# A change to a kernel

A Trainium2 kernel in raw Bass. Each change is traced through the code before it is run; then its result is given, and at the end why.

## The inputs

From the reference program:

~~~python
D_MODEL = 1024
BATCH = 1
SEQ = 256
DEPTH = 2
HEAD_DIM = 64
HEADS_PER_GROUP = 4
GROUP_WIDTH = HEADS_PER_GROUP * HEAD_DIM
N_MIXERS = 4
D_MIX = N_MIXERS * GROUP_WIDTH
MLA_Q_RANK = 192
MLA_KV_RANK = 128
MLA_NOPE_DIM = HEAD_DIM
MLA_ROPE_DIM = 32
MLA_V_DIM = HEAD_DIM
ROPE_THETA = 10000.0
Q_BLOCK = 128
MOBA_BLOCK = 256
MOBA_TOPK = 3
MOBA_Q_CHUNK = 32
CONV_WIDTH = 31
NUM_BUCKETS = 32
MAX_DISTANCE = 1024
NORM_EPS = 1e-6
COLS_MLA = MLA_Q_RANK + MLA_KV_RANK + MLA_ROPE_DIM
COLS_SB = 3 * GROUP_WIDTH
COLS_MOBA = 3 * GROUP_WIDTH
COLS_CONV = 2 * GROUP_WIDTH
COLS_GATE = D_MIX
D_IN_PROJ = COLS_MLA + COLS_SB + COLS_MOBA + COLS_CONV + COLS_GATE
SPLITS = [COLS_MLA, COLS_MLA + COLS_SB, COLS_MLA + COLS_SB + COLS_MOBA,
          COLS_MLA + COLS_SB + COLS_MOBA + COLS_CONV]
CHUNK = 64
N_MIXERS_2 = 2
GLA_HEADS = 4
GLA_DK = D_MODEL // 2
GLA_DV = D_MODEL
GLA_DK_HEAD = GLA_DK // GLA_HEADS
GLA_DV_HEAD = GLA_DV // GLA_HEADS
GLA_GATE_RANK = 16
MAX_REL = 128
def setup_inputs(seed=0):
    out = dict(first_inputs(seed))
    for name, value in second_inputs(seed + 1).items():
        if name != "x":
            out[name + "_2"] = value
    return out
def setup_inputs(seed=0):
    import zlib
    import numpy as np
    out = dict(_drawn_inputs(seed))
    spreads = {}
    factors = {'mla_q_norm_g': 5.222,
     'mla_kv_norm_g': 2.984,
     'conv_ln_b': 3.386,
     'gla_b_gk_2': 7.111,
     'gla_g_norm_2': 23.59,
     'att_b_in_2': 7.52,
     'att_rel_bias_2': 5.903}
    for name, (base, spread) in spreads.items():
        noise = np.random.default_rng([zlib.crc32(name.encode()), seed]).standard_normal(out[name].shape)
        drawn = base * np.exp(spread * noise) if base else spread * noise
        out[name] = __import__('jax').numpy.asarray(drawn.astype(out[name].dtype))
    for name, factor in factors.items():
        out[name] = (out[name] * factor).astype(out[name].dtype)
    return out
~~~

## The kernel

This version passes the check below. Parts that the changes do not touch are left out, as marked.

~~~python
from contextlib import ExitStack
import math
import concourse.bass as bass
from concourse import mybir
import numpy as np
F32 = mybir.dt.float32
U32 = mybir.dt.uint32
I32 = mybir.dt.int32
ALU = mybir.AluOpType
ACT = mybir.ActivationFunctionType
P = 128
S = 256
NT = S // P
D = 1024
KC = D // P
DEPTH = 2
EPS = 1e-6
ROOT_GUESS = 0x5F3759DF
H = 4
# ... lines 20 to 29 left out
UNIT = 2048
SLOTS = 6
# ... lines 32 to 39 left out
(U_MLA0, U_MLA1, U_CA, U_CG, U_BQ, U_BK, U_V0, U_V1, U_CQ, U_CK, U_G0, U_G1, U_G2, U_G3,
 U_O0, U_O1, U_O2, U_O3) = W_AT
# ... lines 42 to 52 left out
ALPHA = (2.0 * DEPTH) ** 0.25
LN_EPS = 1e-5
ATT_H = 16
GROUPS = 16
B_ADA, B_LNG, B_LNB, B_GN, B_QK = 0, 64, 88, 112, 120
NCOLB = 136
ARENA = 21104
AG = 9
NG = 16 + AG
N_GLA = DEPTH * U1
N_FF0 = N_GLA + NG
# ... lines 64 to 74 stand in the diff
        self.sem, self.per = sem, per
    def at(self, layer, k):
        return layer * self.per + k if self.per else k
class Chain:
    def __init__(self, eng, sem):
        self.eng, self.sem, self.n = eng, sem, 0
    def do(self, ins):
        ins.then_inc(self.sem, 1)
        self.n += 1
    def pass_waits(self):
        self.eng.sem_inc(self.sem, 1)
        self.n += 1
    def sync(self, back=0):
        self.eng.wait_ge(self.sem, self.n - back)
def build(nc, x, units, cols, small, post_g, consts, onehot, rel_bias, ccol, crow_in, colb_in, ada_rows,
          ln_rows, low_in, gk_in, att_line, v_row, out):
    with ExitStack() as ctx:
# ... lines 92 to 97 left out
        psum = ctx.enter_context(nc.psum_tensor("bank", [P, 8 * 512], F32))
        bank = [psum[:, 512 * i:512 * (i + 1)] for i in range(8)]
        G, A = bank[:4], bank[4:]
# ... lines 101 to 106 left out
        raw = sb("raw", [P, SLOTS, UNIT])
        xt = sb("xt", [P, NT, D])
# ... lines 109 to 111 left out
        yT = sb("yT", [P, KC, S])
        ada = sb("ada", [P, 2 * D])
        acc = sb("acc", [P, DEPTH, 4 * KC])
# ... lines 115 to 143 left out
        bst = sb("bst", [P, NT, 12])
        bag = sb("bag", [P, NT, 2])
        eps, eps_x = sb("eps", [P, 1]), sb("eps_x", [P, 1])
        pre = sb("pre", [P, DEPTH, KC])
        ssx, ssy, ybias, yneg = sb("ssx", [P, NT]), sb("ssy", [P, 2 * NT]), sb("ybias", [P, NT]), sb("yneg", [P, NT])
        root, neg, inv, err, rst = (sb(n, [P, NT]) for n in ("root", "neg", "inv", "err", "rst"))
# ... lines 150 to 193 left out
        at = views()
        at(NCOL + NSMALL + D + H * S)
        mu_cn, ct_qn = at(NT * MLA_IN + NT * (QR + KVR)), at(3 * S + NT * H * QD)
        OUT_W = DEPTH * [[[lbeta[:, 0:D], nl[:, 0:D], flat3(qT), flat3(kT)],
                 [flat4(qkB), flat4(qkC), mu_cn[:, 0:D], ct_qn[:, 0:D]]]]
        OUT_D = DEPTH * [[[b.rearrange("p (k n) -> p k n", k=2) for b in (
# ... lines 200 to 202 left out
        OUT_S = [ct_qn[:, D:D + 512], flat4(kn)[:, 0:512], flat3(th), flat4(va)]
        view2 = views()
        gate_row = view2(3, D)
# ... lines 206 to 208 left out
        ytmp = view2(NT, D)
# ... lines 210 to 212 left out
        state = view3(3, H, S)
        la, las = (state[:, i].rearrange("p h s -> p (h s)").rearrange("p (t d) -> p t d", t=NT) for i in range(2))
        cum = state[:, 2]
        epos, eneg, eend = view3(H, S), view3(H, S), view3(H, S)
        qf, qb, kf, kb, ke = (view3(H, S) for _ in range(5))
        ken = view3(NT, H, P)
        vg = yT.rearrange("p k s -> p (k s)").rearrange("p (t d) -> p t d", t=NT)
        att = view3(H, NT, P)
# ... lines 221 to 236 left out
        used = [sem(f"used{i}") for i in range(SLOTS)]
# ... lines 238 to 277 left out
        y_ready = event("y_ready", 5)
        conv_ready = event("conv_ready", 2)
        cvp_ready = event("cvp_ready", 3)
# ... lines 281 to 288 left out
        modc_used, coef_ready, gate_used = event("modc_used", 2), event("coef_ready", 2), event("gate_used", 2)
        tp_ready = event("tp_ready", 4)
        y_part, eps_ready = sem("y_part"), sem("eps_ready")
        var_ready, root_ready = event("var_ready", NT), event("root_ready", NT)
# ... lines 293 to 299 left out
        og_psum, og_sq, og_ready, ogp_ready, yg_ready = (sem(n) for n in (
            "og_psum", "og_sq", "og_ready", "ogp_ready", "yg_ready"))
# ... lines 302 to 306 left out
        GATE_ROW = {(0, 0): 0, (0, 1): 1, (1, 0): 0, (1, 1): 2}
        wsum = yT[:].rearrange("p a b -> p (a b)").rearrange("p (i n) -> p i n", i=4)
        wsum_last = gateT[:].rearrange("p a b -> p (a b)").rearrange("p (i n) -> p i n", i=4)
        usum = [b[:].rearrange("p a b -> p (a b)").rearrange("p (i k n) -> p i k n", i=4, k=4) for b in (ytmp, gateT)]
        SB = G + A[1:4]
        OUT_PARTS = ((0, slice(0, D)), (1, slice(0, 512)), (1, slice(512, D)))
# ... lines 313 to 315 left out
        asum = [b.rearrange("p (i k n) -> p i k n", i=4, k=4) for b in (
            arena[:, stay:stay + UNIT], gateT[:].rearrange("p a b -> p (a b)"), ytmp[:].rearrange("p a b -> p (a b)"))]
# ... lines 318 to 322 left out
        MIX_SUMS = [four(flat((ytmp, gateT)[u % 2])) for u in range(7)]
        MIX_SUMS.append(four(state[:, 0:2].rearrange("p i h s -> p (i h s)")))
        MIX_BANKS = ((G[2], G[3]), (A[2], A[3]), (G[2], G[3]), (A[2], A[3]), (A[0], A[1]), (A[2], A[3]),
                     (G[0], G[1]), (G[2], G[3]))
        MIX_OUT = [[ke[:, 2 * u + c].rearrange("p (t n) -> p t n", t=NT) for c in range(2)] for u in range(2)]
        MIX_OUT += [[vg[:, :, S * u + c * P:S * u + (c + 1) * P] for c in range(2)] for u in range(4)]
        MIX_OUT += [[gateT[:, 2 * u + c].rearrange("p (t n) -> p t n", t=NT) for c in range(2)] for u in range(2)]
        mix_tmp = [b[:, 0:384].rearrange("p (i n) -> p i n", i=3) for b in (
            ken.rearrange("p t h d -> p (t h d)"), cum.rearrange("p h s -> p (h s)"))]
        msum_ready, mtsum_ready, mix_drained = (sem(n) for n in ("msum_ready", "mtsum_ready", "mix_drained"))
        w_gated, sum_ready, dev_ready = (sem(n) for n in ("w_gated", "sum_ready", "dev_ready"))
        sx, nmean = sb("sx", [P, 2 * NT]), sb("nmean", [P, NT])
# ... lines 335 to 341 stand in the diff
            eng.wait_ge(landed[n % SLOTS], 16 * (turns + n // SLOTS + 1))
        def wait_used(eng, turns, n):
            eng.wait_ge(used[n % SLOTS], turns + n // SLOTS + 1)
        N_UNITS = units.shape[0]
        block = ctx.enter_context(nc.Block())
        @block.sync
        def _(sp):
            sp.dma_start(cact[:], ccol).then_inc(ccol_in, 16)
            sp.dma_start(xt[:, 0, :], x[0, 0:P, :]).then_inc(x_in[0], 16)
            sp.dma_start(ident, consts[:, K_ID:K_ID + P]).then_inc(ident_in, 16)
            sp.dma_start(xt[:, 1, :], x[0, P:S, :]).then_inc(x_in[1], 16)
            for s in range(SLOTS):
                sp.dma_start(raw[:, s, :], units[s, :, :]).then_inc(landed[s], 16)
# ... lines 355 to 358 left out
            with sp.Fori(1, N_UNITS // SLOTS) as i:
                for s in range(SLOTS):
                    sp.wait_ge(used[s], i)
                    sp.dma_start(raw[:, s, :], units[i * SLOTS + s, :, :]).then_inc(landed[s], 16)
            for i, (t, c) in enumerate(OUT_PARTS):
                sp.wait_ge(xu_ready.sem, xu_ready.at(3, i + 1))
                sp.dma_start(out[0, t * P:(t + 1) * P, c], xt[:, t, c]).then_inc(y_out, 16)
            sp.wait_ge(y_out, 16 * len(OUT_PARTS))
        @block.gpsimd
        def _(pool):
            ch = Chain(pool, pool_step)
            pool.memset(zeros[:], 0.0).then_inc(zeros_ready, 1)
            pool.memset(eps[:], LN_EPS).then_inc(eps_ready, 1)
            pool.memset(eps_x[:], EPS).then_inc(eps_ready, 1)
            pool.memset(relb[:], 1.0).then_inc(ones_ready, 1)
            for l in range(DEPTH):
# ... lines 375 to 397 left out
            for l in range(1, DEPTH):
                layer_vectors(l)
            pool.wait_ge(x_new.sem, 2 * DEPTH + 2)
            pool.dma_start(gate_row[:].rearrange("p r d -> p (r d)"), ada_rows[:, 0:3 * D].to_broadcast([P, 3 * D])).then_inc(row_in, 16)
            pool.dma_start(ln_row[:].rearrange("p g d -> p (g d)"), ln_rows[0, :, :].to_broadcast([P, 2 * D])).then_inc(lnrow_in, 16)
            pool.memset(low[0:32, :], 1.0).then_inc(low_ones, 1)
            pool.memset(att[:], 0.0).then_inc(att_zero, 1)
# ... lines 405 to 409 left out
            pool.dma_start(gate_row[:, 0, :], ada_rows[:, 3 * D:].to_broadcast([P, D])).then_inc(row_in, 16)
            pool.dma_start(vrow[:], v_row.to_broadcast([P, D])).then_inc(line2_in, 16)
            def quad_weights(u):
                n = N_ATT + 3 + u
                w = raw[:, n % SLOTS, :].rearrange("p (k n) -> p k n", k=KC)
# ... lines 415 to 420 left out
                ch.do(pool.tensor_tensor(d[:, 2], a[0][0], a[1][0], ALU.subtract))
                ch.sync(1)
                ch.do(pool.tensor_tensor(d[:, 1], d[:, 0], a[0][0], ALU.subtract))
                ch.sync()
                pool.tensor_tensor(d[:, 3], a[0][1], d[:, 1], ALU.subtract).then_inc(asum_ready, 1)
# ... lines 426 to 457 left out
            pool.wait_ge(gate_used.sem, 4)
            n = N_FF1 + 2 * GROUPS - 1
            wait_landed(pool, 0, n)
            for c in range(2):
                w = raw[:, n % SLOTS, c * D:(c + 1) * D]
                pool.tensor_tensor(w, w, gate_row[:, GATE_ROW[1, 1], :], ALU.mult).then_inc(w_gated, 1)
        @block.scalar
        def _(act):
# ... lines 466 to 483 left out
            def x_square(l, t):
                act.wait_ge(x_new.sem, x_new.at(l, t + 1))
                ch.do(act.activation(nl[:, 0:D], xt[:, t, :], ACT.Square, accum_out=ssx[:, t:t + 1]))
# ... lines 487 to 507 left out
            def root_of(s, t):
                act.wait_ge(var_ready.sem, var_ready.at(s, t + 1))
                act.activation(root[:, t:t + 1], bag[:, t, 1:2], ACT.Sqrt, bias=eps[:]).then_inc(root_ready.sem, 1)
# ... lines 511 to 521 left out
            act.wait_ge(pre_in, 16 * DEPTH)
            layer_input(0, 0)
            for l in range(DEPTH):
# ... lines 525 to 650 left out
            act.activation(epos[:], cum[:], ACT.Exp).then_inc(decay_ready, 1)
            act.activation(eneg[:], cum[:], ACT.Exp, scale=-1.0).then_inc(decay_ready, 1)
# ... lines 653 to 658 left out
            for t in range(NT):
                act.activation(ken[:, t].rearrange("p h d -> p (h d)"), G[2 + t][:], ACT.Copy).then_inc(ken_ready, 1)
            def gates(g0):
                for g in (g0, g0 + 1):
# ... lines 663 to 666 left out
                    else:
                        wait_used(act, 0, N_GLA + GW_AT[8 + g])
# ... lines 669 to 671 left out
            for g in range(2):
                act.activation(state[:, 0, 2 * g:2 * g + 2, :], G[g][:], ACT.Copy).then_inc(st0_ready, 1)
# ... lines 674 to 722 left out
        def _(dve):
# ... lines 724 to 738 left out
            def row_unit(n, before, i, dst):
                wait_landed(dve, 0, n)
                for c in range(2):
# ... lines 742 to 752 left out
                    else:
                        ins.then_inc(used[n % SLOTS], 1)
            def column_unit(n, dst):
                wait_landed(dve, 0, n)
                ch.pass_waits()
                for c in range(2):
# ... lines 759 to 763 left out
                    else:
                        ins.then_inc(used[n % SLOTS], 1)
# ... lines 766 to 799 left out
            def head_max(h0, j, banks, bias, scale, again=False):
# ... lines 801 to 804 left out
                ch.pass_waits()
# ... lines 806 to 821 left out
            def coefficients(s):
                lay, i = s // 2, s % 2
                c = slice(16 * i, 16 * (i + 1))
                wait_used(dve, 0, (A_AT[A1 - 1], U1 + A_AT[A1 - 1], ADA_1[19], ADA_1[19])[s])
# ... lines 826 to 850 left out
            def x_scale(l, t):
# ... lines 852 to 854 left out
                dve.tensor_scalar(xs[:, t, :], xt[:, t, :], rst[:, t:t + 1], None, ALU.mult).then_inc(xs_ready.sem, 1)
# ... lines 856 to 871 left out
            def out_weights(l, half, part):
                u, w = OUT_UNITS[l][2 * half:2 * half + 2], OUT_W[l][half]
                b = [[raw[:, u[h] % SLOTS, k * D:(k + 1) * D] for h in range(2)] for k in range(2)]
                if part == 0:
                    ch.do(dve.tensor_tensor(w[0], b[0][1], b[0][0], ALU.subtract))
                    ch.sync()
                    dve.tensor_tensor(w[1], b[1][1], w[0], ALU.subtract).then_inc(ow_ready.sem, 2)
                elif part == 1:
                    dve.wait_ge(ow_ready.sem, ow_ready.at(l, 4 * half + 2))
                    dve.tensor_tensor(w[3], w[1], b[1][0], ALU.subtract).then_inc(ow_ready.sem, 1)
                else:
                    dve.tensor_tensor(w[2], b[1][1], b[0][1], ALU.subtract).then_inc(ow_ready.sem, 1)
            def out_inputs(l, half):
                d = OUT_D[l][half]
                a = [[yT[:, 4 * half + 2 * k:4 * half + 2 * k + 2, t * P:(t + 1) * P] for k in range(2)] for t in range(NT)]
                ch.do(dve.tensor_tensor(d[0], a[1][0], a[1][1], ALU.add))
                ch.do(dve.tensor_tensor(d[2], a[0][0], a[1][0], ALU.subtract))
                ch.sync(1)
                ch.do(dve.tensor_tensor(d[1], d[0], a[0][0], ALU.subtract))
                ch.sync()
                dve.tensor_tensor(d[3], a[0][1], d[1], ALU.subtract).then_inc(oi_ready.sem, 1)
            def out_sum(l, k, dst, a, b):
                dve.wait_ge(op_ready.sem, op_ready.at(l, k))
                if b is None:
                    ch.do(dve.tensor_copy(dst, a))
                else:
                    ch.do(dve.tensor_tensor(dst, a, b, ALU.add))
                ch.sync()
            def out_told(l, k, i, a, b, op=ALU.add):
                dve.wait_ge(op_ready.sem, op_ready.at(l, k))
# ... lines 902 to 906 left out
            dve.wait_ge(pre_in, 16 * DEPTH)
            for l in range(DEPTH):
# ... lines 909 to 1004 left out
                for j in range(2 * H):
# ... lines 1006 to 1028 left out
                    if j == 1:
# ... lines 1030 to 1033 left out
                        ch.pass_waits()
# ... lines 1035 to 1037 left out
                        dve.tensor_scalar(ms[:, 0:2], bag[:, :, 1], EPS, None, ALU.add).then_inc(ms_ready.sem, 1)
                    if j == 3:
                        inv_root(2 * l + 2, 2)
                        for t in range(NT):
                            dve.tensor_scalar(cnat[:, t, :], G[2][:, t * GW:(t + 1) * GW], bag[:, t, 0:1],
                                              rs[:, t:t + 1], ALU.subtract, ALU.mult).then_inc(cnat_ready.sem, 1)
# ... lines 1044 to 1060 left out
                s0, s1, s2, s3 = OUT_S
# ... lines 1062 to 1082 left out
            def gate_rows(lay):
                dve.wait_ge(row_in, 16 * (lay + 1))
                for r, (g, h, b) in enumerate(zip((0, 0, 1, 1), (0, 1, 0, 1), ROWB[lay])):
                    dve.wait_ge(modr_psum.sem, modr_psum.at(lay, 1 + r // 3))
                    row = gate_row[:, GATE_ROW[lay, g], h * 512:(h + 1) * 512]
                    ins = dve.scalar_tensor_tensor(row, b[:], 1.0, row, ALU.add, ALU.add)
                    if r % 2:
                        ins.then_inc(gate_used.sem, 1)
                    else:
                        ch.do(ins)
            def ada_unit_1(n, idx):
                part, i = idx // 4, idx % 4
                if part in (2, 5):
                    row_unit(n, ADA_1[idx - 1], i, ada[:, part // 3 * D:(part // 3 + 1) * D])
                else:
                    m = (0, 1, 3, 4).index(part)
                    column_unit(n, acc[:, 1, m * KC + 2 * i:m * KC + 2 * i + 2])
# ... lines 1100 to 1109 left out
            def residual(s, t):
# ... lines 1111 to 1121 left out
                ch.pass_waits()
                dve.bn_aggr(bag[:, t, :], bst[:, t, :]).then_inc(var_ready.sem, 1)
                dve.wait_ge(var_ready.sem, var_ready.at(s, t + 1))
# ... lines 1125 to 1134 left out
            def normed(s, t):
                inv_root_of(s, t)
                dve.tensor_scalar(xs[:, t, :], xt[:, t, :], bag[:, t, 0:1], rst[:, t:t + 1], ALU.subtract,
                                  ALU.mult).then_inc(xn_ready.sem, 1)
            def boundary(s, y_waits):
                dve.wait_ge(gate_used.sem, gate_used.at(s // 2, s % 2 + 1))
                if s == 2:
                    dve.wait_ge(xu_ready.sem, xu_ready.at(s - 1, 1))
                for h in range(2):
                    gated(s, 0, h, y_waits[h])
                residual(s, 0)
                if s % 2:
                    gated(s, 1, 0, y_waits[2])
                normed(s, 0)
                for h in range(s % 2, 2):
                    gated(s, 1, h, y_waits[2 + h])
                residual(s, 1)
                normed(s, 1)
            def last_boundary(y_waits):
                def residual_sum(t):
                    for h in range(2):
                        c = slice(h * 512, (h + 1) * 512)
                        y_waits[2 * t + h]()
                        ch.pass_waits()
                        ch.do(dve.tensor_tensor_reduce(out=xt[:, t, c], in0=G[2 * h + t][:], in1=xt[:, t, c], scale=1.0,
# ... lines 1160 to 1165 left out
                def scaled(t):
                    for u, c in OUT_PARTS:
                        if u == t:
                            ch.do(dve.scalar_tensor_tensor(xs[:, t, c], xt[:, t, c], nmean[:, t:t + 1], ln_row[:, 0, c],
                                                           ALU.add, ALU.mult))
                def finished(t):
                    o = slice(t, t + 1)
                    dve.wait_ge(dev_ready, t + 1)
                    ch.do(dve.tensor_scalar(neg[:, o], ssx[:, o], -0.5 / D, -0.5 * LN_EPS, ALU.mult, ALU.add))
                    inv_root_of(3, t)
                    for u, c in OUT_PARTS:
                        if u == t:
                            dve.scalar_tensor_tensor(xt[:, t, c], xs[:, t, c], rst[:, o], ln_row[:, 1, c], ALU.mult,
# ... lines 1179 to 1186 left out
            def y_told(s, n):
                return [lambda k=k: dve.wait_ge(y_part, Y_BASE[s] + k + 1) for k in range(n)]
            def y_used(*units):
                return [lambda n=n: wait_used(dve, 0, n) for n in units]
            def x_piece(s, i):
# ... lines 1192 to 1195 left out
                if i < 2:
                    ch.do(dve.tensor_tensor(xt[:, t, :], xs[:, t, :], ln_row[:, 0, :], ALU.mult))
                else:
                    if t == 0:
                        ch.sync()
                    ins = dve.tensor_tensor(xt[:, t, :], xt[:, t, :], ln_row[:, 1, :], ALU.add)
# ... lines 1202 to 1211 left out
            def token_sums(s, tsum, told):
# ... lines 1213 to 1215 left out
                ch.do(dve.tensor_tensor(tsum[:, 0], b[0][1], b[0][0], ALU.subtract))
                ch.do(dve.tensor_tensor(tsum[:, 2], b[1][1], b[0][1], ALU.subtract))
                ch.sync(1)
                ch.do(dve.tensor_tensor(tsum[:, 1], b[1][1], tsum[:, 0], ALU.subtract))
                ch.sync()
                dve.tensor_tensor(tsum[:, 3], b[1][0], tsum[:, 1], ALU.subtract).then_inc(told, 1)
            def up_sums(n, g):
                w = raw[:, n % SLOTS, :].rearrange("p (k n) -> p k n", k=KC)
# ... lines 1224 to 1227 left out
                ch.do(dve.tensor_tensor(u[:, 2], a[0][0], a[1][0], ALU.subtract))
                ch.sync(1)
                ch.do(dve.tensor_tensor(u[:, 1], u[:, 0], a[0][0], ALU.subtract))
                ch.sync()
                dve.tensor_tensor(u[:, 3], a[0][1], u[:, 1], ALU.subtract).then_inc(usum_ready.sem, 1)
# ... lines 1233 to 1248 left out
            def hidden_sums(s, g, k):
# ... lines 1250 to 1252 left out
                ch.do(dve.tensor_tensor(hsum[:, k, 2], a[0][0], a[1][0], ALU.subtract))
                ch.sync(1)
                ch.do(dve.tensor_tensor(hsum[:, k, 1], hsum[:, k, 0], a[0][0], ALU.subtract))
                ch.sync()
                dve.tensor_tensor(hsum[:, k, 3], a[0][1], hsum[:, k, 1], ALU.subtract).then_inc(hsum_ready.sem, 1)
            def weight_sums(n, w=wsum):
                b = [[raw[:, n % SLOTS, c * D + h * 512:c * D + (h + 1) * 512] for h in range(2)] for c in range(2)]
                wait_landed(dve, 0, n)
                ch.do(dve.tensor_tensor(w[:, 0], b[0][1], b[0][0], ALU.subtract))
                ch.do(dve.tensor_tensor(w[:, 2], b[1][1], b[0][1], ALU.subtract))
                ch.sync(1)
                ch.do(dve.tensor_tensor(w[:, 1], b[1][1], w[:, 0], ALU.subtract))
                ch.sync()
                dve.tensor_tensor(w[:, 3], w[:, 1], b[1][0], ALU.subtract).then_inc(wsum_ready.sem, 1)
            def seven_sums(last):
                p = [b[:] for b in SB]
                c = [[ytmp[:, t, h * 512:(h + 1) * 512] for h in range(2)] for t in range(NT)]
# ... lines 1270 to 1280 left out
                ch.do(dve.tensor_tensor(c[1][0], c[1][0], p[3], ALU.subtract))
                ch.sync(2)
                dve.tensor_tensor(c[0][1], c[0][1], p[2], ALU.add).then_inc(seven_ready.sem, 1)
            def half_residual(s, h):
                lay, g = s // 2, s % 2
                c = slice(h * 512, (h + 1) * 512)
                dve.wait_ge(seven_ready.sem, seven_ready.at(lay, 1))
                for t in range(NT):
                    ch.do(dve.tensor_tensor(ytmp[:, t, c], ytmp[:, t, c], gate_row[:, GATE_ROW[lay, g], c], ALU.mult))
                for t in range(NT):
                    ch.sync(1)
                    ch.do(dve.scalar_tensor_tensor(xt[:, t, c], xt[:, t, c], ALPHA, ytmp[:, t, c], ALU.mult, ALU.add))
                ch.sync()
            def groups(s, n0, per):
# ... lines 1295 to 1298 left out
                for g in range(SEVEN - 1):
# ... lines 1300 to 1310 left out
                    if per == 9:
                        ada_unit_1(ADA_1[AG + g], AG + g)
                if per == 9:
                    ada_unit_1(ADA_1[AG + SEVEN - 1], AG + SEVEN - 1)
                    coefficients(2)
                    coefficients(3)
                dve.wait_ge(gate_used.sem, gate_used.at(lay, 2))
# ... lines 1318 to 1324 left out
            def mixer_weights(u):
                n = N_GLA + GW_AT[2 + u]
                w = raw[:, n % SLOTS, :].rearrange("p (k n) -> p k n", k=KC)
# ... lines 1328 to 1330 left out
                if u >= 2:
                    wait_used(dve, 0, N_GLA + GW_AT[u])
                ch.do(dve.tensor_tensor(d[:, 0], a[1][0], a[1][1], ALU.add))
                ch.do(dve.tensor_tensor(d[:, 2], a[0][0], a[1][0], ALU.subtract))
                ch.sync(1)
                ch.do(dve.tensor_tensor(d[:, 1], d[:, 0], a[0][0], ALU.subtract))
                ch.sync()
                dve.tensor_tensor(d[:, 3], a[0][1], d[:, 1], ALU.subtract).then_inc(msum_ready, 1)
            def mixer_sums(u):
                b = [x[:].rearrange("p (i n) -> p i n", i=4) for x in MIX_BANKS[u]]
                c, o = mix_tmp[u // 3 > 0], MIX_OUT[u]
                wait_used(dve, 0, N_GLA + GW_AT[2 + u])
# ... lines 1343 to 1360 left out
            ada_unit_1(ADA_1[0], 0)
            dve.wait_ge(las_ready, 1)
            for t in range(NT):
                dve.scalar_tensor_tensor(la[:, t, :], A[t][:], 0.0, las[:, t, :], ALU.min, ALU.subtract).then_inc(la_ready, 1)
            ada_unit_1(ADA_1[1], 1)
# ... lines 1366 to 1369 left out
            for i in range(2):
                dve.wait_ge(decay_ready, 18 if i else 2)
                for g in range(2):
                    b, c = G[g][:].rearrange("p (h s) -> p h s", h=2), slice(2 * g, 2 * g + 2)
                    if i == 0:
                        for dst, e in ((qf, epos), (qb, eneg)):
                            dve.scalar_tensor_tensor(dst[:, c, :], b, GLA_SCALE, e[:, c, :], ALU.mult, ALU.mult).then_inc(qkm_ready, 1)
                    else:
                        for dst, e in ((kf, eneg), (kb, epos)):
                            dve.tensor_tensor(dst[:, c, :], ke[:, c, :], e[:, c, :], ALU.mult).then_inc(qkm_ready, 1)
                        dve.wait_ge(qkm_ready, 6 + 3 * g)
                        dve.tensor_tensor(ke[:, c, :], ke[:, c, :], eend[:, c, :], ALU.mult).then_inc(qkm_ready, 1)
# ... lines 1382 to 1386 left out
            ada_unit_1(ADA_1[2], 2)
# ... lines 1388 to 1391 left out
            ada_unit_1(ADA_1[3], 3)
# ... lines 1393 to 1395 left out
            for t in range(NT):
                dve.wait_ge(attp_ready, t + 1)
                for i, m in enumerate((lower, upper)):
                    if i:
                        dve.wait_ge(att_ready, 2 * t + 1)
                    dve.copy_predicated(att[:, :, t, :], m.unsqueeze(1).to_broadcast([P, H, P]),
                                        A[2 * t + i][:].rearrange("p (h q) -> p h q", h=H)).then_inc(att_ready, 1)
            for c, (b0, b1) in ((1, G[2:4]), (2, G[0:2])):
                dve.wait_ge(stp_ready, c + 1)
                if c == 1:
                    dve.wait_ge(st0_ready, 2)
                else:
                    dve.wait_ge(st_ready, H)
                for h in range(H):
                    e = (c + 1) * CHUNK - 1
                    dve.scalar_tensor_tensor(state[:, c, h, :], state[:, c - 1, h, :], epos[:, h, e:e + 1],
                                             (b0, b1)[h // 2][:, (h % 2) * S:(h % 2 + 1) * S], ALU.mult,
# ... lines 1413 to 1418 stand in the diff
            for t in range(NT):
# ... lines 1420 to 1435 stand in the diff
            stage_tiles(2)
            token_sums(2, tsum, quad_tsum)
            def quad_sums(u, c):
                b = [x[:].rearrange("p (i n) -> p i n", i=4) for x in QUAD_BANKS[u % 3]]
                wait_used(dve, 0, N_ATT + 3 + u)
                ch.do(dve.tensor_copy(c[:, 6], b[0][:, 0]))
                ch.sync()
                ch.do(dve.tensor_tensor(c[:, 0:5:4], c[:, 6:7].to_broadcast([P, 2, P]), b[0][:, 1:3], ALU.add))
                ch.sync()
                ch.do(dve.tensor_tensor(c[:, 5], c[:, 4], b[0][:, 3], ALU.add))
# ... lines 1446 to 1470 left out
            def four_heads(qd, more=True):
# ... lines 1472 to 1495 left out
                dve.tensor_scalar(yT[:, 2 * qd:2 * qd + 2, :], G[3][:].rearrange("p (c s) -> p c s", c=2), 1.0, None,
# ... lines 1497 to 1506 left out
            boundary(2, y_told(2, 2) + y_used(N_FF1 - 2, N_FF1 - 1))
            stage_tiles(3)
            groups(3, N_FF1, 6)
            last_boundary(y_told(3, 3) + y_used(N_FF1 + 2 * GROUPS - 1))
        @block.tensor
        def _(pe):
            def unit_t(turns, n, act_t, b):
                s = n % SLOTS
                wait_landed(pe, turns, n)
                for c in range(2):
                    for k in range(KC):
                        mm = pe.matmul(b[:, c * S:(c + 1) * S], raw[:, s, k * 256 + c * P:k * 256 + (c + 1) * P],
                                       act_t[:, k, :], start=(k == 0), stop=(k == KC - 1))
                mm.then_inc(used[s], 1)
            def unit_n(turns, n, act_t, banks, half, width=512):
                s = n % SLOTS
                wait_landed(pe, turns, n)
                for t in range(NT):
                    for k in range(4):
                        mm = pe.matmul(banks[t][:, 0:width], act_t[:, 4 * half + k, t * P:(t + 1) * P],
                                       raw[:, s, k * 512:k * 512 + width],
                                       start=(half == 0 and k == 0), stop=(half == 1 and k == 3))
                mm.then_inc(used[s], 1)
# ... lines 1530 to 1559 left out
            def first_units(l, t):
                for half, u in enumerate((U_MLA0, U_MLA1)):
                    wait_landed(pe, T1 * l, u)
                    for k in range(4):
                        if t == 1 and half == 1:
                            pe.wait_ge(ht_dve.sem, ht_dve.at(l, k + 1))
                        else:
                            pe.wait_ge(ht_act.sem, ht_act.at(l, 8 * t + 4 * half + k + 1))
                        mm = pe.matmul(A[t][:, 0:MLA_IN], hT[:, 4 * half + k, t * P:(t + 1) * P],
                                       raw[:, u % SLOTS, k * 512:k * 512 + MLA_IN],
# ... lines 1570 to 1576 stand in the diff
                b = [[[raw[:, u[h] % SLOTS, (2 * k + c) * 512:(2 * k + c + 1) * 512] for c in range(2)]
                      for h in range(2)] for k in range(2)]
                x, y = ((a[0][0], b[0][0]), (a[0][1], b[1][0]), (d[3], b[1][1]), (a[1][1], w[3]), (d[0], w[0]),
                        (d[1], w[1]), (d[2], w[2]))[j]
                for c in range(2):
                    mm = pe.matmul(OUT_BANKS[l][j][:], x[c] if isinstance(x, list) else x[:, c],
                                   y[c] if isinstance(y, list) else y[:, 512 * c:512 * (c + 1)],
                                   start=half == 0 and c == 0, stop=half == 1 and c == 1)
                    if c == 0 and free is not None:
                        mm.then_inc(used[free % SLOTS], 1)
                if half == 1:
                    mm.then_inc(op_ready.sem, 1)
# ... lines 1589 to 1591 left out
            for l in range(DEPTH):
# ... lines 1593 to 1604 left out
                for t in range(NT):
                    c = slice(t * P, (t + 1) * P)
# ... lines 1607 to 1613 left out
                for t in range(NT):
                    c = slice(t * P, (t + 1) * P)
# ... lines 1616 to 1623 left out
                unit_n(T1 * l, U_V0, hT, G[0:2], 0)
                unit_n(T1 * l, U_V1, hT, G[0:2], 1)
                pe.wait_ge(qk_ready.sem, qk_ready.at(l, 2))
                pe.wait_ge(upc_ready.sem, upc_ready.at(l, 2))
                for h in range(H):
                    r = slice(HD * (h % 2), HD * (h % 2) + HD)
# ... lines 1630 to 1632 left out
                for h in range(H):
                    r = slice(HD * (h % 2), HD * (h % 2) + HD)
# ... lines 1635 to 1661 left out
                def head_scores(j):
# ... lines 1663 to 1665 left out
                    else:
                        r = slice(HD * (h % 2), HD * (h % 2) + HD)
                        scores(8 * l, j, A[1 + j % 2], qkC[r, 0, h // 2, :], qkC[r, 1, h // 2, :])
                def head_values(j):
# ... lines 1670 to 1672 left out
                    else:
                        c = slice(GW + h * HD, GW + (h + 1) * HD)
# ... lines 1675 to 1720 left out
                for u in (U_O0, U_O1):
                    wait_landed(pe, T1 * l, u)
                out_product(l, 0, 0)
                out_product(l, 0, 1)
# ... lines 1725 to 1731 left out
                pe.wait_ge(oi_ready.sem, oi_ready.at(l, 1))
                pe.wait_ge(ow_ready.sem, ow_ready.at(l, 3))
                out_product(l, 0, 5, U_O0)
                out_product(l, 0, 4)
                out_product(l, 0, 2)
                pe.wait_ge(y_ready.sem, y_ready.at(l, 5))
                for u in (U_O2, U_O3):
                    wait_landed(pe, T1 * l, u)
                pe.wait_ge(ow_ready.sem, ow_ready.at(l, 4))
                out_product(l, 1, 0, U_O1)
                out_product(l, 1, 1)
                pe.wait_ge(oi_ready.sem, oi_ready.at(l, 2))
                pe.wait_ge(ow_ready.sem, ow_ready.at(l, 8))
                out_product(l, 1, 5, U_O2)
                out_product(l, 1, 4)
                out_product(l, 1, 2)
                out_product(l, 0, 6, U_O3)
                out_product(l, 1, 6)
                out_product(l, 0, 3)
                out_product(l, 1, 3)
            def modulation(lay):
                wait_used(pe, 0, (U1 + A_AT[3], ADA_1[23])[lay])
# ... lines 1754 to 1771 left out
            def unit_tile(s, n, b, t, after=0):
                wait_landed(pe, 0, n)
                wait_tile(s, t, after)
                for c in range(2):
                    for k in range(KC):
                        if c == 0:
                            wait_tile(s, t, k)
                        mm = pe.matmul(b[:, c * S + t * P:c * S + (t + 1) * P],
                                       raw[:, n % SLOTS, k * 256 + c * P:k * 256 + (c + 1) * P],
                                       hT[:, k, t * P:(t + 1) * P], start=(k == 0), stop=(k == KC - 1))
                if t == NT - 1:
                    mm.then_inc(used[n % SLOTS], 1)
            def seven_products(s, n, g, part=None, stop=False, wsum=wsum):
                k = g % 3
                b = [[raw[:, n % SLOTS, c * D + h * 512:c * D + (h + 1) * 512] for h in range(2)] for c in range(2)]
# ... lines 1787 to 1794 left out
                if part != 0:
# ... lines 1796 to 1801 left out
                    product(3, a[1][1], wsum[:, 3]).then_inc(used[n % SLOTS], 1)
            def up_products(s, n, g, part):
                lay = s // 2
                w = raw[:, n % SLOTS, :].rearrange("p (k n) -> p k n", k=KC)
# ... lines 1806 to 1821 left out
                else:
# ... lines 1823 to 1825 left out
                    product(2, lambda k: u[:, 3, k], lambda k: hT[:, 4 + k, P:S]).then_inc(used[n % SLOTS], 1)
            def last_group(s, n):
# ... lines 1828 to 1830 left out
                for c in range(2):
                    if c == 1:
                        pe.wait_ge(bank_free.sem, bank_free.at(s // 2, 1))
                    for i in range(KC):
                        mm = pe.matmul(A[2 * c][:, 0:S], raw[:, n % SLOTS, i * 256 + c * P:i * 256 + (c + 1) * P],
                                       hT[:, i, :], start=(i == 0), stop=(i == KC - 1))
                    mm.then_inc((last_up.sem, used[n % SLOTS])[c], 1)
# ... lines 1838 to 1842 left out
                for t in range(NT):
                    for c in range(2):
                        pe.wait_ge(hid_ready.sem, hid_ready.at(s // 2, SEVEN + 1 + c))
                        for h in range(2):
                            mm = pe.matmul(G[2 * h + t][:], hid[:, k, c, t * P:(t + 1) * P],
                                           raw[:, n % SLOTS, c * D + h * 512:c * D + (h + 1) * 512], start=c == 0, stop=c == 1)
                            if c == 1 and 2 * t + h < 3:
                                mm.then_inc(y_part, 1)
                mm.then_inc(used[n % SLOTS], 1)
# ... lines 1852 to 1874 left out
            def mixer_unit(u, free=None):
                n = N_GLA + GW_AT[2 + u]
                w = raw[:, n % SLOTS, :].rearrange("p (k n) -> p k n", k=KC)
# ... lines 1878 to 1894 left out
                product(6, lambda k: a[:, 3, k], lambda k: hT[:, 4 + k, P:S]).then_inc(used[n % SLOTS], 1)
            for t in range(NT):
                pe.wait_ge(x_new.sem, x_new.at(DEPTH, t + 1))
                transposes(0, t, xt, UB[t])
                for w in range(2):
                    unit_tile(0, N_GLA + GW_AT[w], G[w], t, 3 + 4 * w if t == 0 else 0)
                if t == 0:
                    pe.wait_ge(ob_ready.sem, ob_ready.at(DEPTH - 1, 3))
# ... lines 1903 to 1909 left out
            pe.wait_ge(gate_used.sem, 2)
# ... lines 1911 to 1927 left out
            for t in range(NT):
                for h in range(H):
                    mm = pe.transpose(G[2 + t][:, h * P:(h + 1) * P], ke[:, h, t * P:(t + 1) * P], ident)
# ... lines 1931 to 1935 left out
            for t in range(NT):
                c = slice(t * P, (t + 1) * P)
                for i, (k, q) in enumerate(((kf, qf), (kb, qb))):
# ... lines 1939 to 1941 left out
            for c, b in ((0, G[0:2]), (1, G[2:4]), (2, G[0:2])):
# ... lines 1943 to 1946 left out
                r = slice(CHUNK * (c % 2), CHUNK * (c % 2) + CHUNK)
                for h in range(H):
                    mm = pe.matmul(b[h // 2][:, (h % 2) * S:(h % 2 + 1) * S], ken[r, c // 2, h, :],
# ... lines 1950 to 1952 left out
            for t in range(NT):
# ... lines 1954 to 1956 left out
                for h in range(H):
                    o = A[2 * t + h // 2][:, (h % 2) * S:(h % 2 + 1) * S]
                    if t > 0:
                        pe.matmul(o, att[:, h, t, :], vg[:, t, h * S:(h + 1) * S], start=True, stop=False)
                    for c in range(2 * t, 2 * t + 2):
                        r = slice(CHUNK * (c % 2), CHUNK * (c % 2) + CHUNK)
                        if t == 0:
                            mm = pe.matmul(o[r, :], att[:, h, t, r], vg[:, t, h * S:(h + 1) * S], start=True, stop=c == 0)
                        if c > 0:
                            mm = pe.matmul(o[r, :], qf[:, h, c * CHUNK:(c + 1) * CHUNK], state[:, c - 1, h, :],
                                           start=False, stop=True)
                mm.then_inc(og_psum, 1)
            for g in range(2, 4):
                unit_t(0, N_GLA + GW_AT[8 + g], hT, G[g])
            pe.wait_ge(og_ready, 8)
            for q in range(4):
                if q == 2:
                    pe.wait_ge(gate_ready, 4)
                for i in range(2):
                    for t in range(NT):
# ... lines 1977 to 1997 stand in the diff
            def value_tile(qd, t):
                n = N_ATT + 3 * qd + 2
                wait_landed(pe, 0, n)
                for k in range(KC):
                    mm = pe.matmul(G[2][:, t * GW:(t + 1) * GW], hT[:, k, t * P:(t + 1) * P],
                                   raw[:, n % SLOTS, k * GW:(k + 1) * GW], start=(k == 0), stop=(k == KC - 1))
                if t == NT - 1:
                    mm.then_inc(used[n % SLOTS], 1)
            def quad_unit(u):
                n = N_ATT + 3 + u
                w = raw[:, n % SLOTS, :].rearrange("p (k n) -> p k n", k=KC)
# ... lines 2009 to 2025 left out
                product(6, lambda k: a[:, 3, k], lambda k: hT[:, 4 + k, P:S]).then_inc(used[n % SLOTS], 1)
            def out_part(n, b, t, k0, k1, start=False, stop=False):
                for k in range(k0, k1):
                    mm = pe.matmul(b[:], yT[:, k, t * P:(t + 1) * P], raw[:, n % SLOTS, (k % 4) * 512:(k % 4 + 1) * 512],
# ... lines 2030 to 2047 left out
            def four_heads(qd, more=True):
# ... lines 2049 to 2054 left out
                else:
                    pe.wait_ge(quad_drained, 9)
                    pe.wait_ge(oq_ready.sem, 2)
                    unit_n(0, N_ATT + 12, yT, G[0:2], 0)
# ... lines 2059 to 2073 left out
                else:
# ... lines 2075 to 2081 left out
                    out_part(N_ATT + 14, G[0], 0, 6, 8, stop=True).then_inc(y_part, 1)
                    out_part(N_ATT + 15, G[2], 0, 4, 8, stop=True).then_inc(y_part, 1)
                    out_part(N_ATT + 13, G[3], 1, 0, 4, start=True).then_inc(used[(N_ATT + 13) % SLOTS], 1)
                    out_part(N_ATT + 14, G[1], 1, 6, 8, stop=True).then_inc(used[(N_ATT + 14) % SLOTS], 1)
                    out_part(N_ATT + 15, G[3], 1, 4, 8, stop=True).then_inc(used[(N_ATT + 15) % SLOTS], 1)
# ... lines 2087 to 2093 left out
            pe.wait_ge(gate_used.sem, 4)
# ... lines 2095 to 2145 left out
def lay_out(i):
# ... lines 2147 to 2152 left out
    for l in range(DEPTH):
# ... lines 2154 to 2167 left out
        cols.append(np.concatenate([
# ... lines 2169 to 2174 left out
        small.append(np.concatenate([
# ... lines 2176 to 2183 left out
    part = [None] * NG
    for n, u in zip(GW_AT + GA_AT, ws + ada1[:AG]):
        part[n] = u
    units += part
    for l in range(DEPTH):
# ... lines 2189 to 2191 left out
        units.append(f1[0])
        for g in range(1, SEVEN):
            units += [f1[g], f2[g - 1]]
            if l == 0:
                units.append(ada1[AG + g - 1])
        units.append(f2[SEVEN - 1])
        if l == 0:
            units.append(ada1[AG + SEVEN - 1])
# ... lines 2200 to 2205 left out
    b_ada, b_in = i["b_ada_2"].reshape(DEPTH, 6, D), i["att_b_in_2"][0].reshape(3, D)
    ln_g, ln_b = i["ln_g_2"].reshape(2 * DEPTH, D), i["ln_b_2"].reshape(2 * DEPTH, D)
# ... lines 2208 to 2223 left out
def kernel(**inputs):
# ... lines 2225 to 2228 left out
    args = [nc.dram_tensor(n, a.shape, F32, kind="ExternalInput").ap() for n, a in arrays.items()]
    args.append(nc.dram_tensor("out_dram", (1, S, D), F32, kind="ExternalOutput").ap())
    build(nc, *args)
    return run(nc, [arrays], core_ids=[0]).results[0]["out_dram"]
~~~

## The check

Each version is built for the chip and then run in the instruction-level simulator with its race detector on. The run must end, and the outputs must be finite and agree with the reference within bounds. A version can fail by a data race, a semaphore race, a deadlock, NaN or inf, wrong values, a read of memory that it has not written, or a refusal by the build. The simulator fills memory that was never written with NaN and refuses most reads of bytes that still belong to an earlier tile. The race detector takes semaphore waits and drains, with what follows from them, as order. Queue order serves between TensorE's matmuls and transposes, except in the row-tile case below; on another engine it does not order a compute instruction's write after an earlier compute instruction's read, whatever the distance. It also counts as data races, when nothing orders them, two engines on one PSUM bank and 32-partition quadrant, reads included; two matmuls from different row tiles of one tiling mode into one bank and quadrant; and two Pool instructions in which different Q7 cores both read or both write the same 16 partitions, the cores being counted from each operand's start partition. A wait on an engine's compute instruction covers its earlier compute instructions. Most reads of SBUF or PSUM bytes last written under another tensor's name are refused, padding included.

## Change 1, to the kernel above

~~~diff
--- before.py
+++ after.py
@@ -64,11 +64,11 @@
 N_ATT = N_FF0 + 2 * GROUPS + 15
 N_FF1 = N_ATT + 16
 SEVEN = GROUPS - 1
-GW_AT = [w + w // 2 for w in range(12)] + [NG - 4 + w for w in range(4)]
-GA_AT = [3 * a + 2 for a in range(6)] + [18 + a for a in range(AG - 6)]
+GW_AT = [w + w // 2 for w in range(12)] + [18 + w for w in range(4)]
+GA_AT = [3 * a + 2 for a in range(6)] + [22 + a for a in range(AG - 6)]
 ADA_1 = [N_GLA + n for n in GA_AT] + [N_FF0 + 3 + 3 * g for g in range(SEVEN - 1)] + [N_FF0 + 2 + 3 * (SEVEN - 1)]
 RE = 2 * DEPTH
-Y_BASE = (0, 2, 5, 7)
+Y_BASE = (0, 0, 3, 5)
 HE = 8 * DEPTH
 class Event:
     def __init__(self, sem, per):
@@ -335,7 +335,14 @@
         dump = tsum.rearrange("p i k n -> p (i k n)")[:, 0:D]
         ow_ready, oi_ready, op_ready, ob_ready = (event(*e) for e in (
             ("ow_ready", 8), ("oi_ready", 2), ("op_ready", 7), ("ob_ready", 4)))
-        OUT_UNITS = DEPTH * [(U_O0, U_O1, U_O2, U_O3)]
+        OUT_UNITS = DEPTH * [(U_O0, U_O1, U_O2, U_O3)] + [tuple(N_GLA + GW_AT[12 + w] for w in range(4))]
+        MIXER = DEPTH
+        row = lambda b: b.rearrange("p h s -> p (h s)")
+        two = lambda b: [b[:, i].rearrange("p (k n) -> p k n", k=2) for i in range(H)]
+        OUT_W.append([[row(kf), row(kb), row(qb), row(ke)],
+                      [row(eneg), row(eend), ken.rearrange("p t h d -> p (t h d)"), row(epos)]])
+        OUT_D.append([two(att.rearrange("p h t q -> p h (t q)")), two(qf)])
+        MIX_S = [state[:, i // 2, i % 2 * 2:i % 2 * 2 + 2].rearrange("p h s -> p (h s)") for i in range(4)]
         OUT_BLOCKS = ((0, 0), (0, 1), (1, 1), (1, 0))
         out_block = [gateT[:].rearrange("p a b -> p (a b)")[:, 512 * i:512 * (i + 1)] for i in range(4)]
         def wait_landed(eng, turns, n):
@@ -1413,6 +1420,10 @@
                                              ALU.add).then_inc(st_ready, 1)
             for a in (4, 5):
                 ada_unit_1(ADA_1[a], a)
+            for n in OUT_UNITS[MIXER][0:2]:
+                wait_landed(dve, 0, n)
+            out_weights(MIXER, 0, 0)
+            out_weights(MIXER, 0, 1)
             dve.wait_ge(og_sq, 8)
             dve.tensor_scalar(ms[:], ss[:], 1.0 / S, EPS, ALU.mult, ALU.add).then_inc(ms_ready.sem, 1)
             inv_root(RE + 1, 8)
@@ -1420,16 +1431,56 @@
                 for h in range(H):
                     dve.tensor_scalar(xs[:, t, h * S:(h + 1) * S], A[2 * t + h // 2][:, (h % 2) * S:(h % 2 + 1) * S],
                                       rs[:, 4 * t + h:4 * t + h + 1], None, ALU.mult).then_inc(og_ready, 1)
+            out_weights(MIXER, 0, 2)
+            for n in OUT_UNITS[MIXER][2:4]:
+                wait_landed(dve, 0, n)
+            out_weights(MIXER, 1, 0)
             for q in range(4):
                 dve.wait_ge(ogp_ready, q + 1)
                 for i in range(2):
                     c = 2 * q + i
                     dve.scalar_tensor_tensor(yT[:, c, :], G[q][:, i * S:(i + 1) * S], colb[:, B_GN + c:B_GN + c + 1],
                                              gateT[:, c, :], ALU.mult, ALU.mult).then_inc(yg_ready, 1)
-            for a in (6, 7, 8):
+                if q % 2:
+                    dve.wait_ge(yg_ready, 2 * q + 2)
+                    out_inputs(MIXER, q // 2)
+            out_weights(MIXER, 1, 1)
+            out_weights(MIXER, 1, 2)
+            for a in (6, 7):
                 ada_unit_1(ADA_1[a], a)
+            def mixer_block(k, told, a, b, op=ALU.add):
+                t, h = OUT_BLOCKS[k]
+                c = slice(512 * h, 512 * (h + 1))
+                dve.wait_ge(op_ready.sem, op_ready.at(MIXER, told))
+                ch.do(dve.tensor_tensor(ytmp[:, t, c], a, b, op))
+                ch.sync()
+                ch.do(dve.tensor_tensor(ytmp[:, t, c], ytmp[:, t, c], gate_row[:, GATE_ROW[0, 0], c], ALU.mult))
+                ch.sync()
+                ch.do(dve.scalar_tensor_tensor(xt[:, t, c], xt[:, t, c], ALPHA, ytmp[:, t, c], ALU.mult, ALU.add))
+                ch.sync()
+                ch.do(dve.bn_stats(bst[:, t, 6 * h:6 * h + 6], xt[:, t, c]))
+            def mixer_variance(t):
+                ch.sync()
+                ch.pass_waits()
+                dve.bn_aggr(bag[:, t, :], bst[:, t, :]).then_inc(var_ready.sem, 1)
+                dve.wait_ge(var_ready.sem, var_ready.at(0, t + 1))
+                ch.do(dve.tensor_scalar(neg[:, t:t + 1], bag[:, t, 1:2], -0.5, -0.5 * LN_EPS, ALU.mult, ALU.add))
+            s0, s1, s2, s3 = MIX_S
+            dve.wait_ge(gate_used.sem, gate_used.at(0, 1))
+            out_sum(MIXER, 1, s0, A[0][:], None)
+            mixer_block(0, 2, s0, G[0][:])
+            out_sum(MIXER, 3, s1, s0, A[3][:])
+            out_sum(MIXER, 4, s3, s1, A[1][:])
+            mixer_block(1, 5, s3, G[2][:])
+            mixer_variance(0)
+            normed(0, 0)
+            out_sum(MIXER, 6, s2, s1, A[2][:])
+            mixer_block(2, 6, s2, A[1][:])
+            mixer_block(3, 7, s2, G[1][:], ALU.subtract)
+            mixer_variance(1)
+            normed(0, 1)
             up_sums(N_FF0 + 1, 1)
-            boundary(0, y_told(0, 2) + y_used(N_GLA + GW_AT[14], N_GLA + GW_AT[15]))
+            ada_unit_1(ADA_1[8], 8)
             stage_tiles(1)
             groups(1, N_FF0, 9)
             boundary(1, y_told(1, 3) + y_used(N_ATT - 1))
@@ -1570,7 +1621,7 @@
                                        start=(half == 0 and k == 0), stop=(half == 1 and k == 3))
                     if t == NT - 1:
                         mm.then_inc(used[u % SLOTS], 1)
-            OUT_BANKS = DEPTH * [(A[3], G[0], G[1], A[1], A[2], A[0], G[2])]
+            OUT_BANKS = DEPTH * [(A[3], G[0], G[1], A[1], A[2], A[0], G[2]), (A[0], G[0], G[2], G[1], A[1], A[3], A[2])]
             def out_product(l, half, j, free=None):
                 u, d, w = OUT_UNITS[l][2 * half:2 * half + 2], OUT_D[l][half], OUT_W[l][half]
                 a = [[[yT[:, 4 * half + 2 * k + c, t * P:(t + 1) * P] for c in range(2)] for k in range(2)] for t in range(NT)]
@@ -1977,21 +2028,32 @@
                         mm = pe.transpose(G[q][:, i * S + t * P:i * S + (t + 1) * P],
                                           xs[:, t, (2 * q + i) * P:(2 * q + i + 1) * P], ident)
                 mm.then_inc(ogp_ready, 1)
-            for w in range(2):
-                pe.wait_ge(yg_ready, 4 * w + 4)
-                unit_n(0, N_GLA + GW_AT[12 + w], yT, G[2 * w:2 * w + 2], 0)
-            n = N_GLA + GW_AT[14]
-            for i in range(2):
-                wait_landed(pe, 0, n + i)
-            for t in range(NT):
-                for h in range(2):
-                    for k in range(4):
-                        mm = pe.matmul(G[2 * h + t][:], yT[:, 4 + k, t * P:(t + 1) * P],
-                                       raw[:, (n + h) % SLOTS, k * 512:(k + 1) * 512], start=False, stop=k == 3)
-                    if t == 0:
-                        mm.then_inc(y_part, 1)
-                    else:
-                        mm.then_inc(used[(n + h) % SLOTS], 1)
+            pe.wait_ge(yg_ready, 4)
+            u = OUT_UNITS[MIXER]
+            for n in u[0:2]:
+                wait_landed(pe, 0, n)
+            out_product(MIXER, 0, 0)
+            out_product(MIXER, 0, 1)
+            pe.wait_ge(oi_ready.sem, oi_ready.at(MIXER, 1))
+            pe.wait_ge(ow_ready.sem, ow_ready.at(MIXER, 3))
+            out_product(MIXER, 0, 5, u[0])
+            out_product(MIXER, 0, 4)
+            pe.wait_ge(yg_ready, 8)
+            out_product(MIXER, 0, 2)
+            for n in u[2:4]:
+                wait_landed(pe, 0, n)
+            pe.wait_ge(ow_ready.sem, ow_ready.at(MIXER, 4))
+            out_product(MIXER, 1, 0, u[1])
+            out_product(MIXER, 1, 1)
+            pe.wait_ge(oi_ready.sem, oi_ready.at(MIXER, 2))
+            pe.wait_ge(ow_ready.sem, ow_ready.at(MIXER, 8))
+            out_product(MIXER, 1, 5, u[2])
+            out_product(MIXER, 1, 4)
+            out_product(MIXER, 1, 2)
+            out_product(MIXER, 0, 6, u[3])
+            out_product(MIXER, 1, 6)
+            out_product(MIXER, 0, 3)
+            out_product(MIXER, 1, 3)
             pe.wait_ge(zeros_ready, 1)
             net(1, N_FF0, 9)
             modulation(1)
~~~

### Trace

1. Hunks, in order.
 - Constants: `GW_AT` tail becomes 18..21, `GA_AT` tail 22..24, `Y_BASE` becomes (0, 0, 3, 5).
 - Setup: `OUT_UNITS`, `OUT_W` and `OUT_D` gain entry 2 (`MIXER`), over kf, kb, qb, ke, eneg, eend, ken, epos, att, qf. `MIX_S` lies over state planes 0 and 1.
 - DVE before `og_sq`: waits for two units, `out_weights(MIXER, 0, 0)` and part 1.
 - DVE after that: remaining sums, `mixer_block`, `mixer_variance`; `boundary(0, ...)` goes; ada unit 8 moves after `up_sums`.
 - PE: third `OUT_BANKS` row.
 - PE: direct output products replaced by 14 `out_product` calls.

2. Do the unit indices still tile `part`? NG = 25. The first twelve `GW_AT` values are 0,1,3,4,6,7,9,10,12,13,15,16; the first six `GA_AT` are 2,5,8,11,14,17. The tails 18..21 and 22..24 complete 0..24 with no repeat. `lay_out` uses the same lists, so host order follows.

3. Do the weights mean the same thing? The old code read `raw[..., k*512:(k+1)*512]`, two column halves for K chunks 0..3 and two for 4..7. `out_product` reads unit `u[h]` at `(2*k+c)*512`, the same layout. `out_weights` takes `k*D:(k+1)*D`, which is chunks 2k and 2k+1. Each w view has 4*256 = 1024 columns (ken 2*4*128 = 1024), and each d view is [P, 2, 128]. Shapes agree.

4. Is the algebra right? d0 = a10+a11, d1 = d0-a00, d2 = a00-a10, d3 = a01-d1; w0 = b01-b00, w1 = b11-w0, w2 = b11-b01, w3 = w1-b10. The row maps p0→A0, p1→G0, p2→G2, p3→G1, p4→A1, p5→A3, p6→A2. DVE forms s0 = p0, block (0,0) = p0+p1, s1 = p0+p5, s3 = s1+p4, block (0,1) = s3+p2, s2 = s1+p6, block (1,1) = s2+p4, block (1,0) = s2-p3. That is the Winograd form, with correct signs.

5. Do `op_ready` counts match? Only half 1 increments. Its order is j = 0,1,5,4,2,6,3, giving 14+1 to 14+7. DVE waits 1 for A0, 2 for G0, 3 for A3, 4 for A1, 5 for G2, 6 for A2, 7 for G1. Each bank has received both halves by then and no later product rewrites it. The Trainium skill's PSUM page demands that two engines stay off one bank and quadrant; within this block they do.

6. Do half 0 products overwrite banks still being read? The A banks hold the head outputs, read by DVE before `og_ready` reaches 8, which PE awaits before the transposes. G0 and G1 are read in q = 0 and 1, covered by `yg_ready` 4. G2 is written only after `yg_ready` 8. Start flags: `start` at half 0, c 0; `stop` at half 1, c 1; one group per bank. Closed.

7. Are raw slots freed too early? u[0] is released by product (0,5) at c = 0, after `ow_ready` 16+3: both DVE sums that read b00 and b10 are complete, and PE products 0 and 1 precede. u[1] is released in (1,0), after 16+4 and after (0,2). u[2] follows 16+8. u[3] follows (1,2) on PE and the same 16+8. TensorE completes matmuls in order, as the Trainium skill's tensor engine page states, so each release covers its readers.

8. Can DVE's early unit waits deadlock? Unit 18 needs the slot of unit 12, and 19 that of 13; those are mixer units 6 and 7 (`GW_AT[2 + u]`), whose calls are in omitted earlier lines. Unit 20 needs 14, ada 4, already issued on DVE. Unit 21 needs 15, consumed by `unit_t` for g = 2, which PE issues before waiting on `og_ready`. `up_sums` needs unit 26, freed by unit 20 in (1,5), which depends on no later DVE work. Ada 8 (unit 24) blocks only unit 30 and the loads behind it. No cycle is visible.

9. Is scratch dead when reused? kf, kb and ke are overwritten before `og_sq`. Their PE readers end with the score products, and DVE has waited `attp_ready` 2; the ke transposes are earlier on PE. qb has the same cover. att and qf are rewritten after `og_sq` 8, which follows `og_psum`. ken is covered by `stp_ready` 3. epos was last read by DVE itself in the state loop; `st_ready` to PE, `og_psum`, then `og_sq` brings that read back to DVE in order. `MIX_S` overwrites state after the same chain. The destination of ScalarE's squares is omitted, so no clash with kf, kb or ke can be shown.

10. Are same-engine DVE dependencies guarded? `out_inputs` follows a wait on `yg_ready` 4 or 8. `mixer_block` puts `ch.sync()` between every dependent pair, and `mixer_variance` syncs before `bn_aggr`, then waits `var_ready` 1 or 2 before reading bag. No DVE instruction takes two PSUM tensors. `up_sums` writes gateT only after `yg_ready` 8 was awaited. Closed.

11. Which waits left with `boundary(0)`? The two y_part and two used waits go; `op_ready` replaces them. The y_part increments of that stage go too: y_part base for stage 1 becomes 0, stage 2 becomes 3, stage 3 becomes 5. The three waits of stage 1 and two of stage 2 fit. The `gate_used` wait is kept and `normed` still signals `xn_ready`.

12. Can PE enter `net(1, ...)` while DVE still needs banks? After `normed(0, 0)`, DVE still reads A2, A1 and G1; earlier G1 and G3 were pending. The banks that `net` writes for tile 0 and the value of `UB` are omitted. At the layer-to-mixer step, PE transposes tile 0 into `UB[0]` and writes G0 and G1 before awaiting `ob_ready` 3, while p4 (A2), p6 (G2) and p3 (A1) are pending by the old row. Hence `UB[0]` should avoid A1, A2 and G2. The targets of the first transposes and of the first `unit_tile` in `net` stay unseen, a residual risk. Tile 1 needs `normed(0, 1)`, which follows every bank read.

13. Weighing: algebra, counts, slots and scratch lifetimes close on printed lines. The riskiest access is the late DVE read of A1 and A2 beside PE's next tile 0, whose target banks are omitted. If anything fails, it would be a bank race there. The forecast is a pass.

Verdict before the run: it passes the check (chance of passing: 72 in 100).

### Result

The version failed with a data race.

~~~text
PsumBankConflict: PSUM bank conflict (core 0): DVE READ(bank) and the earlier PE WRITE(bank) both use PSUM bank 2, partitions 0-31, and nothing orders them: the earlier instruction is PE instruction #705 and engine DVE is only synchronized with PE instructions through #699.
Prior Instruction I-5071 :  PE Matmult out=[dt.float32@bank_set+1024:[[4096, 128], [1, 512]]] in=[dt.float32@raw_set+3584:[[12288, 128], [1, 512]], dt.float32@arena_set+14609:[[21104, 128], [1, 128]]] start_tensor_calc=False stop_tensor_calc=False tile_size=(128, 128) tile_position=(0, 0) 
Current Instruction I-1973 : DVE TensorScalarPtr wait:S[cvp_ready]>=6 out=[dt.float32@yT_set+1536:[[2048, 128], [1, 256]]] in=[dt.float32@bank_set+1024:[[4096, 128], [1, 256]], dt.float32@arena_set+79:[[21104, 128], [1, 1]], dt.float32@gateT_set+1536:[[2048, 128], [1, 256]]] op0=AluOpType.add reverse0=False op1=AluOpType.mult reverse1=False apply_transpose=False is_tensor_scalar_addr=False is_scalar_tensor_tensor=True is_tensor_tensor_scan=False negate_second_output=False  update:S[y_ready]++1
~~~

## Trying a fix

DVE's read is the layer loop's write of `yT` chunk 6 from G[2] (offset 1024) after `cvp_ready` 6, which is layer 1 because that event counts 3 per layer. PE #705 writes G[2] from `raw` offset 3584, slot 1 column 1536, against an `arena` operand, start and stop both off. That is `out_product(1, 0, 2)` at c = 1: `d[3]` times `b[1][1]`. The old row sends j = 2 to G[1]; its G[2] product, j = 6, reads no `raw`. The changed line `OUT_BANKS = DEPTH * [(...), (...)]` repeats both tuples, so the rows alternate: layer 1 gets the mixer row and `MIXER` = 2 the layer row. The repair must give rows 0 and 1 the layer banks and row 2 the mixer's. More waits would leave DVE adding the wrong banks. `OUT_UNITS`, `OUT_W` and `OUT_D` append correctly.

~~~diff
--- before.py
+++ after.py
@@ -1622,5 +1622,5 @@
                     if t == NT - 1:
                         mm.then_inc(used[u % SLOTS], 1)
-            OUT_BANKS = DEPTH * [(A[3], G[0], G[1], A[1], A[2], A[0], G[2]), (A[0], G[0], G[2], G[1], A[1], A[3], A[2])]
+            OUT_BANKS = DEPTH * [(A[3], G[0], G[1], A[1], A[2], A[0], G[2])] + [(A[0], G[0], G[2], G[1], A[1], A[3], A[2])]
             def out_product(l, half, j, free=None):
                 u, d, w = OUT_UNITS[l][2 * half:2 * half + 2], OUT_D[l][half], OUT_W[l][half]
~~~

Layer 1 returns to the banks of the passing kernel, so product 2 leaves G[2] alone while the convolution is read. The mixer gets the row that its DVE sums expect, with matching `op_ready` counts. No count or space changes. What the first fault may hide is the mixer tail: DVE reads A[1], A[2] and G[1] after `normed(0, 0)`, while left-out lines of `net` may already write tile 0. That, and the unseen destination of the squares, is the remaining risk. Chance of passing: 77 in 100.

The patched version passed the check.

The pass confirms the cause: with the row order mended, the race is gone and no second fault shows in the simulator, though the patched version was not run on a chip. The patch cures the fault. It adds no wait and gives up no part of the change. `OUT_UNITS` already has this form and `OUT_W` and `OUT_D` use `append`, so no other printed place needs mending.

## Why change 1 failed

`DEPTH * [a, b]` repeats the whole list, so with `DEPTH` = 2 its rows alternate; a row meant for the mixer alone has to be added after the product. Before the change, the first product of a layer to write `G[2]` was `out_product(l, 0, 6, U_O3)`, which stands behind `pe.wait_ge(y_ready.sem, y_ready.at(l, 5))`. Product (0, 2) comes ahead of that wait. A chip would be harmed: the read can find overwritten data, and the Trainium skill's PSUM page makes an overlap on one bank and quadrant a `PSUM_COLLISION`.

The trace in hindsight. Step 1 went wrong by calling the addition a "third `OUT_BANKS` row", and step 4 built on it: "The row maps p0→A0, p1→G0, p2→G2". Neither evaluated `DEPTH * [a, b]` at index 1 or 2. The neighbouring `OUT_UNITS = DEPTH * [...] + [tuple(...)]` has the right form and made the difference visible. Expanding both lists shows four entries against three.

Step 5 inherits the error: its bank-by-bank conclusions hold for the patched version, not for the failing one, where `MIXER` product 0 lands in `A[3]` and product 5 in `A[0]` while DVE takes `A[0]` as product 0. Step 6's statements about the mixer's banks hold with either row, but it did not ask the same question of layer 1. Step 13 repeats the error when it says that algebra and counts close on printed lines.

Step 12 reasons about layer 1 "by the old row", which that layer no longer had. No step set the layer loop's products against the changed table. The `net` overlap named as the residual risk was not what failed, and the patched version keeps that order and passes.

To carry over. When a change appends a row to a per-layer table built as `DEPTH * [...]`, write out the resulting list and look up every index in use, the unchanged layers included.
